# Slot one-hots for the MoE gather merged across both expert choices, plus the order of the xs row writes and one PE filler matmul

A Trainium2 kernel in raw Bass, reviewed for correctness before it was run.

## The reference

~~~python
import jax, jax.numpy as jnp
from jax import lax
import numpy as np
D_MODEL = 1024
BATCH = 1
SEQ = 256
DEPTH = 2
N_META = 16
N_A_LAYERS = DEPTH // 2
N_B_LAYERS = DEPTH - N_A_LAYERS
M_HEADS = 4
M_DV = D_MODEL // M_HEADS
M_DK = M_DV // 2
M_CHUNK = 64
GATE_CAP = 15.0
M_PROJ = 2 * M_HEADS * M_DK + 2 * D_MODEL + 2 * M_HEADS
F_HEADS = 16
F_HD = D_MODEL // F_HEADS
Q_BLOCK = 128
N_GROUPS = 4
EXP_PER_GROUP = 4
N_EXPERTS = N_GROUPS * EXP_PER_GROUP
TOP_K_IN_GROUP = 2
D_EXPERT = D_MODEL // 4
EPS = 1e-6
NEG = -1e30
kernel_name = "mlstm_fox_yoco_hmoe_trunk"
def rmsnorm(x, g):
    xf = x.astype(jnp.float32)
    y = xf * lax.rsqrt(jnp.mean(xf * xf, axis=-1, keepdims=True) + EPS)
    return (y * g.astype(jnp.float32)).astype(x.dtype)
def _heads(t, n, d):
    b, l = t.shape[:2]
    return t.reshape(b, l, n, d).transpose(0, 2, 1, 3)
def mlstm_mixer(h, w_in, b_gate, g_out, w_out):
    B, L, _ = h.shape
    f32 = jnp.float32
    qk_w = M_HEADS * M_DK
    proj = h @ w_in
    q, k, v, o, gates = jnp.split(proj, [qk_w, 2 * qk_w, 2 * qk_w + D_MODEL, 2 * qk_w + 2 * D_MODEL], axis=-1)
    gates = gates.astype(f32) + b_gate.astype(f32)
    gates = GATE_CAP * jnp.tanh(gates / GATE_CAP)
    i_pre = gates[..., :M_HEADS].transpose(0, 2, 1)
    log_f = jax.nn.log_sigmoid(gates[..., M_HEADS:]).transpose(0, 2, 1)
    pad = M_CHUNK - N_META
    def pad_seq(t, val=0.0):
        return jnp.pad(t, [(0, 0), (0, 0), (pad, 0)] + [(0, 0)] * (t.ndim - 3), constant_values=val)
    q = pad_seq(_heads(q, M_HEADS, M_DK).astype(f32) * (M_DK ** -0.5))
    k = pad_seq(_heads(k, M_HEADS, M_DK).astype(f32))
    v = pad_seq(_heads(v, M_HEADS, M_DV).astype(f32))
    li = pad_seq(i_pre, NEG)
    lf = pad_seq(log_f, 0.0)
    Lp = L + pad
    NC = Lp // M_CHUNK
    def chunk(t):
        return t.reshape(t.shape[:2] + (NC, M_CHUNK) + t.shape[3:])
    q, k, v, li, lf = chunk(q), chunk(k), chunk(v), chunk(li), chunk(lf)
    b = jnp.cumsum(lf, axis=-1)
    g_tot = b[..., -1]
    a = g_tot[..., None] - b + li
    m_loc = jnp.max(a, axis=-1)
    wts = jnp.exp(a - m_loc[..., None])
    kv_loc = jnp.einsum('bhncd,bhnce->bhnde', k * wts[..., None], v)
    n_loc = jnp.einsum('bhncd,bhnc->bhnd', k, wts)
    def step(carry, inp):
        c_prev, n_prev, m_prev = carry
        g, m_l, kv_l, n_l = inp
        m_new = jnp.maximum(g + m_prev, m_l)
        s_old = jnp.exp(g + m_prev - m_new)
        s_loc = jnp.exp(m_l - m_new)
        c_new = s_old[..., None, None] * c_prev + s_loc[..., None, None] * kv_l
        n_new = s_old[..., None] * n_prev + s_loc[..., None] * n_l
        return (c_new, n_new, m_new), (c_prev, n_prev, m_prev)
    init = (jnp.zeros((B, M_HEADS, M_DK, M_DV), f32), jnp.zeros((B, M_HEADS, M_DK), f32),
            jnp.zeros((B, M_HEADS), f32))
    mv = lambda t: jnp.moveaxis(t, 2, 0)
    _, (c_st, n_st, m_st) = lax.scan(step, init, (mv(g_tot), mv(m_loc), mv(kv_loc), mv(n_loc)))
    c_st = jnp.moveaxis(c_st, 0, 2)
    n_st = jnp.moveaxis(n_st, 0, 2)
    m_st = jnp.moveaxis(m_st, 0, 2)
    causal = jnp.tril(jnp.ones((M_CHUNK, M_CHUNK), bool))
    dmat = jnp.where(causal, b[..., :, None] - b[..., None, :] + li[..., None, :], NEG)
    bq = b + m_st[..., None]
    m_t = jnp.maximum(jnp.max(dmat, axis=-1), bq)
    s_mat = jnp.einsum('bhncd,bhnsd->bhncs', q, k) * jnp.exp(dmat - m_t[..., None])
    inter = jnp.exp(bq - m_t)
    num = (jnp.einsum('bhncs,bhnse->bhnce', s_mat, v)
           + inter[..., None] * jnp.einsum('bhncd,bhnde->bhnce', q, c_st))
    den = s_mat.sum(-1) + inter * jnp.einsum('bhncd,bhnd->bhnc', q, n_st)
    hout = num / jnp.maximum(jnp.abs(den), jnp.exp(-m_t))[..., None]
    hout = hout.reshape(B, M_HEADS, Lp, M_DV)[:, :, pad:].transpose(0, 2, 1, 3)
    hout = rmsnorm(hout.astype(h.dtype), g_out)
    hout = hout * jax.nn.sigmoid(o.astype(f32)).astype(h.dtype).reshape(B, L, M_HEADS, M_DV)
    return hout.reshape(B, L, D_MODEL) @ w_out
def shared_kv(s, g_kv, w_kv, b_fg, g_k):
    h = rmsnorm(s, g_kv)
    k, v, f_pre = jnp.split(h @ w_kv, [D_MODEL, 2 * D_MODEL], axis=-1)
    k = rmsnorm(_heads(k, F_HEADS, F_HD), g_k)
    v = _heads(v, F_HEADS, F_HD)
    log_f = jax.nn.log_sigmoid(f_pre.astype(jnp.float32) + b_fg.astype(jnp.float32))
    F = jnp.cumsum(log_f, axis=1).transpose(0, 2, 1)
    return k, v, F
def fox_mixer(h, w_q, g_q, w_o, k, v, F):
    B, S, _ = h.shape
    L = k.shape[2]
    q = rmsnorm(_heads(h @ w_q, F_HEADS, F_HD), g_q) * (F_HD ** -0.5)
    nb = S // Q_BLOCK
    qb = q.reshape(B, F_HEADS, nb, Q_BLOCK, F_HD).transpose(2, 0, 1, 3, 4)
    fqb = F[:, :, N_META:].reshape(B, F_HEADS, nb, Q_BLOCK).transpose(2, 0, 1, 3)
    qpos = (N_META + jnp.arange(S, dtype=jnp.int32)).reshape(nb, Q_BLOCK)
    kpos = jnp.arange(L, dtype=jnp.int32)
    def block(args):
        qi, fi, pi = args
        s = (jnp.einsum('bhqd,bhkd->bhqk', qi, k).astype(jnp.float32)
             + fi[..., None] - F[:, :, None, :])
        s = jnp.where(kpos[None, :] <= pi[:, None], s, NEG)
        p = jax.nn.softmax(s, axis=-1).astype(v.dtype)
        return jnp.einsum('bhqk,bhkd->bhqd', p, v)
    o = lax.map(block, (qb, fqb, qpos))
    o = o.transpose(1, 0, 3, 2, 4).reshape(B, S, D_MODEL)
    return o @ w_o
def hier_moe(h, w_group, b_group, w_router, b_router, w_gate, w_up, w_down):
    shp = h.shape
    x = h.reshape(-1, D_MODEL)
    T = x.shape[0]
    f32 = jnp.float32
    gl = (x @ w_group).astype(f32) + b_group.astype(f32)
    top_g = jnp.argmax(gl, axis=-1)
    p_g = jnp.take_along_axis(jax.nn.softmax(gl, axis=-1), top_g[:, None], axis=-1)
    el = ((x @ w_router).astype(f32) + b_router.astype(f32)).reshape(T, N_GROUPS, EXP_PER_GROUP)
    el_g = jnp.take_along_axis(el, top_g[:, None, None], axis=1)[:, 0]
    top_v, top_i = lax.top_k(el_g, TOP_K_IN_GROUP)
    p_e = jax.nn.softmax(top_v, axis=-1) * p_g
    eidx = top_g[:, None] * EXP_PER_GROUP + top_i
    gates = (jax.nn.one_hot(eidx, N_EXPERTS, dtype=f32) * p_e[..., None]).sum(1).astype(x.dtype)
    y = jnp.zeros_like(x)
    for grp in range(N_GROUPS):
        sl = slice(grp * EXP_PER_GROUP, (grp + 1) * EXP_PER_GROUP)
        hg = jnp.einsum('td,edf->tef', x, w_gate[sl])
        hu = jnp.einsum('td,edf->tef', x, w_up[sl])
        act = jax.nn.silu(hg) * hu * gates[:, sl, None]
        y = y + jnp.einsum('tef,efd->td', act, w_down[sl])
    return y.reshape(shp)
def setup_inputs(seed: int = 0) -> dict:
    key = jax.random.key(seed)
    ks = jax.random.split(key, 24)
    f32 = jnp.float32
    def nrm(k, shape, fan):
        return jax.random.normal(k, shape, f32) * (fan ** -0.5)
    def gain(k, shape):
        return 1.0 + 0.02 * jax.random.normal(k, shape, f32)
    NA, NB = N_A_LAYERS, N_B_LAYERS
    kb1, kb2 = jax.random.split(ks[4])
    m_b_gate = jnp.concatenate([
        -2.0 + 0.5 * jax.random.normal(kb1, (NA, M_HEADS), f32),
        jax.random.uniform(kb2, (NA, M_HEADS), f32, 3.0, 6.0)], axis=-1)
    return {
        "x": jax.random.normal(ks[0], (BATCH, SEQ, D_MODEL), f32),
        "meta_tokens": jax.random.normal(ks[1], (N_META, D_MODEL), f32),
        "norm_mix": gain(ks[2], (DEPTH, D_MODEL)),
        "norm_ffn": gain(ks[3], (DEPTH, D_MODEL)),
        "m_w_in": nrm(ks[5], (NA, D_MODEL, M_PROJ), D_MODEL),
        "m_b_gate": m_b_gate,
        "m_g_out": gain(ks[6], (NA, M_HEADS, M_DV)),
        "m_w_out": nrm(ks[7], (NA, D_MODEL, D_MODEL), D_MODEL),
        "kv_norm": gain(ks[8], (D_MODEL,)),
        "kv_w": nrm(ks[9], (D_MODEL, 2 * D_MODEL + F_HEADS), D_MODEL),
        "kv_b_f": jax.random.uniform(ks[10], (F_HEADS,), f32, 1.0, 6.0),
        "k_norm": gain(ks[11], (F_HD,)),
        "f_w_q": nrm(ks[12], (NB, D_MODEL, D_MODEL), D_MODEL),
        "f_q_norm": gain(ks[13], (NB, F_HD)),
        "f_w_o": nrm(ks[14], (NB, D_MODEL, D_MODEL), D_MODEL),
        "moe_w_group": nrm(ks[15], (DEPTH, D_MODEL, N_GROUPS), D_MODEL),
        "moe_b_group": 0.01 * jax.random.normal(ks[16], (DEPTH, N_GROUPS), f32),
        "moe_w_router": nrm(ks[17], (DEPTH, D_MODEL, N_EXPERTS), D_MODEL),
        "moe_b_router": 0.01 * jax.random.normal(ks[18], (DEPTH, N_EXPERTS), f32),
        "moe_w_gate": nrm(ks[19], (DEPTH, N_EXPERTS, D_MODEL, D_EXPERT), D_MODEL),
        "moe_w_up": nrm(ks[20], (DEPTH, N_EXPERTS, D_MODEL, D_EXPERT), D_MODEL),
        "moe_w_down": nrm(ks[21], (DEPTH, N_EXPERTS, D_EXPERT, D_MODEL), D_EXPERT),
    }
def reference(x, meta_tokens, norm_mix, norm_ffn, m_w_in, m_b_gate, m_g_out, m_w_out,
              kv_norm, kv_w, kv_b_f, k_norm, f_w_q, f_q_norm, f_w_o,
              moe_w_group, moe_b_group, moe_w_router, moe_b_router,
              moe_w_gate, moe_w_up, moe_w_down):
    B = x.shape[0]
    meta = jnp.broadcast_to(meta_tokens[None].astype(x.dtype), (B, N_META, D_MODEL))
    h = jnp.concatenate([meta, x], axis=1)
    k_sh = v_sh = F_sh = None
    for l in range(DEPTH):
        if l < N_A_LAYERS:
            h = h + mlstm_mixer(rmsnorm(h, norm_mix[l]), m_w_in[l], m_b_gate[l], m_g_out[l], m_w_out[l])
        else:
            if l == N_A_LAYERS:
                k_sh, v_sh, F_sh = shared_kv(h, kv_norm, kv_w, kv_b_f, k_norm)
                h = h[:, N_META:]
            j = l - N_A_LAYERS
            h = h + fox_mixer(rmsnorm(h, norm_mix[l]), f_w_q[j], f_q_norm[j], f_w_o[j], k_sh, v_sh, F_sh)
        h = h + hier_moe(rmsnorm(h, norm_ffn[l]), moe_w_group[l], moe_b_group[l], moe_w_router[l],
                         moe_b_router[l], moe_w_gate[l], moe_w_up[l], moe_w_down[l])
    return h
_drawn_inputs = setup_inputs
def setup_inputs(seed=0):
    import zlib
    import numpy as np
    out = dict(_drawn_inputs(seed))
    spreads = {}
    factors = {'kv_norm': 5.565, 'k_norm': 4.201, 'f_q_norm': 7.382}
    for name, (base, spread) in spreads.items():
        noise = np.random.default_rng([zlib.crc32(name.encode()), seed]).standard_normal(out[name].shape)
        drawn = base * np.exp(spread * noise) if base else spread * noise
        out[name] = __import__('jax').numpy.asarray(drawn.astype(out[name].dtype))
    for name, factor in factors.items():
        out[name] = (out[name] * factor).astype(out[name].dtype)
    return out
~~~

## The kernel before

This version passed the check below.

Parts that the change does not touch are left out, as marked.

~~~python
import concourse.bass as bass
from concourse import mybir
from contextlib import ExitStack
F32 = mybir.dt.float32
BF16 = mybir.dt.bfloat16
I32 = mybir.dt.int32
ALU = mybir.AluOpType
ACT = mybir.ActivationFunctionType
AX = mybir.AxisListType
P = 128
D = 1024
KB = D // P
SEQ = 256
META = 16
NT = SEQ + META
EPS = 1e-6
NEG = -1e30
TILES = [(0, 128, META), (1, 128, META + 128), (2, META, 0)]
KTILES = [(0, 128, 0), (1, 128, 128), (2, META, 256)]
MH, MDK, MDV = 4, 128, 256
GATE_CAP = 15.0
FH, FHD = 16, 64
NE, NG, EPG = 16, 4, 4
FE = 256
CAP = 64
NPAIR = NE // 2
NSLOT = NE * CAP
HALF_CAP = CAP // 2
OVF_MAX = 15
HALF = D // 2
UC = 256
RING = 12
PU = 6
NXG = 3
NY = 3
LIVE = 2048.0
MIX0, MIX1, FFN0, FFN1, KVN, GOUT = 0, 8, 16, 24, 32, 40
def build(nc, io, out):
    ctx = ExitStack()
    with ctx:
        def sb(name, shape, dt=F32):
            return ctx.enter_context(nc.sbuf_tensor(name, shape, dt))
        sems = {}
        def sem(name):
            if name not in sems:
                sems[name] = ctx.enter_context(nc.semaphore(name))
# ... lines 47 to 91 left out
        comb = big[:, NY * D:NY * D + NPAIR * NT].rearrange("p (b t) -> p b t", t=NT)
        sel = big[:, 0:6 * 256].bitcast(BF16).rearrange("p (c t s) -> p c t s", c=2, t=3)
        ident = sb("ident", [P, P])
        identb = sb("identb", [P, P], BF16)
# ... lines 96 to 104 left out
        iota_i = big[:, D:D + 256].bitcast(I32)
        iota_f = sb("iota_f", [P, 256])
        s_cols = sb("s_cols", [P, NPAIR])
        kcol = sb("kcol", [P, OVF_MAX])
# ... lines 109 to 125 left out
        RW, RC = 33, 32
# ... lines 127 to 149 left out
        t4 = sb("t4", [P, 3, 4])
        t4b = sb("t4b", [P, 3, 4])
        og = sb("og", [P, 3, NG])
        rank = rt[:, 348:408].rearrange("p (t g e) -> p t g e", t=3, g=NG + 1)
        beats = colT[0][:, 0:240]
        v12 = sb("v12", [P, 2, 3, 1])
        pg = sb("pg", [P, 3, 1])
        ex = sb("ex", [P, 3, 1])
        dn = sb("dn", [P, 3, 1])
        dv = sb("dv", [P, 3, 1])
        t16 = rt[:, 0:96].rearrange("p (c t e) -> p c t e", c=2, t=3)
        e12 = rt[:, 96:192].rearrange("p (c t e) -> p c t e", c=2, t=3)
        eall = sb("eall", [P, 3, NE], BF16)
        mk = rt[:, 192:240].rearrange("p (t e) -> p t e", t=3)
        slots = rt[:, 240:288].rearrange("p (t e) -> p t e", t=3)
        tok4 = sb("tok4", [P, 4, 3])
        row4 = colT[0][0:32 + MH, :]
        idx = sb("idx", [P, NPAIR], I32)
        posc = colT[1][:, 128:128 + 4 * NE]
        nov4 = colT[1][:, 192:192 + 4 * NE].rearrange("p (e r) -> p e r", r=4)
        nov = sb("nov", [P, NE])
        over = sb("over", [P, 2, NE])
        bef = sb("bef", [P, NE])
        idk = ctmp[0:1, 0:OVF_MAX * NE].rearrange("p (k e) -> p k e", e=NE)
        idf = sb("idf", [1, OVF_MAX])
        ktot = sb("ktot", [1, 1])
        tbl = sb("tbl", [1, 1 + OVF_MAX], I32)
        ovs = sb("ovs", [P, 2, 3])
        oidx = sb("oidx", [P, 1], I32)
        osel = rsB[:, 0:192].bitcast(BF16).rearrange("p (c t s) -> p c t s", c=2, t=3)
        oselp = [ctmp[:, i * CAP:(i + 1) * CAP] for i in range(3)]
        ocomb = comb[:, 0, :]
        bank = [ctx.enter_context(nc.psum_tensor(f"bank{i}", [P, 512], F32)) for i in range(8)]
        xs = [nc.dram_tensor(f"xs{l}", [n_, D], F32, kind="Internal").ap() for l, n_ in ((0, NT), (1, SEQ))]
        cs_dram = nc.dram_tensor("cs_dram", [FH, NT], F32, kind="Internal").ap()
        PH = {"q0": 4, "k0": 4, "v0": 8, "o0": 8, "out0": 8, "kqv1": 24, "out1": 8}
        PHASES = ["q0", "k0", "v0", "o0", "out0", "kqv1", "out1"]
# ... lines 187 to 192 left out
        U_MOE = [U_FIRST["out0"] + 4, U_FIRST["out1"] + 4]
        w_in, kv_w = io["m_w_in"][0], io["kv_w"]
        SRC = {"q0": [(w_in, 0)], "k0": [(w_in, 512)], "v0": [(w_in, 1024)], "o0": [(w_in, 2048)],
               "out0": [(io["m_w_out"][0], 0)], "kqv1": [(kv_w, 0), (io["f_w_q"][0], 0), (kv_w, D)],
               "out1": [(io["f_w_o"][0], 0)]}
        def unit_of(ph, c):
            turns = len(SRC[ph])
            j, kind = divmod(c, turns)
            return U_FIRST[ph] + turns * (j // 2) + kind, j % 2
        def unit(s):
            return ring[:, s % RING, :].rearrange("p (k c) -> p k c", c=UC)
        def beside(l, b, par):
            return (l, b, par) == (1, 2, 0)
        BESIDE = list(range(U_MOE[1] + 2 * PU, U_MOE[1] + 2 * PU + 2)) + [U_MOE[1] + 2 * PU + 4]
        def unit_flat(s):
            if s in BESIDE:
                return (hxT[:, 0, 0:2 * D], hxT[:, 1, 0:2 * D], tok_flat[:, 0:2 * D])[BESIDE.index(s)]
            return ring[:, s % RING, :]
        def unit_gate_up(g, q):
            if g in BESIDE:
                return hxT[:, 0:2, q * FE:(q + 1) * FE]
            return ring[:, g % RING:g % RING + 2, q * FE:(q + 1) * FE]
        def unit_down(s):
            if s in BESIDE:
                return unit_flat(s).rearrange("p (f d) -> p f d", d=D)
            return ring[:, s % RING, :].rearrange("p (f d) -> p f d", d=D)
        def expert_units(l, b, par):
            s = U_MOE[l] + PU * b
            return s + 2 * par, s + 2 * par + 1, s + 4 + par
        def arrived(s):
            if s in BESIDE:
                return sem("beside_arrived"), 16 * len(BESIDE)
            left_out = sum(1 for o in BESIDE if o < s and o % RING == s % RING)
            return sem(f"unit_arrived{s % RING}"), 16 * (s // RING + 1 - left_out)
        TR = ["vt0"]
        ORDER = {"proj": PHASES, "tr": TR}
        def before(kind, ph):
            return sum(PH.get(p, 8) for p in ORDER[kind][:ORDER[kind].index(ph)])
        def done(kind, ph, n):
            return sem(f"{kind}_done"), before(kind, ph) + n
        def read(kind, ph, b, n):
            return sem(f"{kind}_read{b}"), before(kind, ph) // 2 + n
        def wait_bank(pe, kind, ph, j):
            if before(kind, ph) + j >= 2:
                pe.wait_ge(*read(kind, ph, j % 2, j // 2))
        LAYER0 = {"xs_written": 48, "rows_made": 2, "gather_issued": 1, "idx_ready": 4, "tx_done": 16, "ktot_ready": 1, "lgT_ready": 1, "lg_tr":
                  1, "rs_ffn": 1, "xr_tr": 6, "soft_in": 2, "soft_exp": 2, "xr_read":
                  1, "lg_read": 1, "bc_mm": 4, "bc_ready": 4, "xT_read": 8, "xT_read0": 9, "gu_done": 8, "silu_done": 8,
                  "act_ready": 8, "down_done": 16, "y_read0": 8, "y_read1": 8, "eall_ready": 1, "pos_mm": 1,
                  "sel_ready": 5, "idx_mm": 4, "tok4_ready": 1, "row4_mm": 1, "row4_ready": 1, "at_done": 8,
                  "at_read": 8, "comb_ready": 8, "c_done": 64, "x_in0": 48, "x_in_late": 16, "x_in1": 48, "x_in2": 32}
        def in_layer(name, l, n):
            return sem(name), l * LAYER0[name] + n
        def alone(eng):
            eng.sem_inc(sem("wait_holder"), 1)
        def tiles_of(l):
            return TILES[:3 - l], (NT, SEQ)[l], (0, META)[l]
        UNITS = [(1, 0), (1, 1), (0, 0), (0, 1)]
        OP, OD = 7, 9
        block = ctx.enter_context(nc.Block())
        @block.sync
        def _(sp):
            def slot_is_free(s):
                if s in BESIDE:
                    sp.wait_ge(*in_layer("xr_tr", 1, 4))
                    sp.wait_ge(*in_layer("x_in_late", 1, 16))
                    if s == BESIDE[2]:
                        sp.wait_ge(*in_layer("xs_written", 1, 32))
                    return
                old = s - RING
                if old in BESIDE:
# ... lines 264 to 290 left out
            def load_moe(l):
# ... lines 292 to 294 left out
                            slot_is_free(s)
                            sp.dma_start(unit_flat(s), w[l, 2 * b + par, :, :].rearrange("(p k) c -> p (k c)", k=KB)) \
                                .then_inc(arrived(s)[0], 16)
                def down(b, pars=(0, 1)):
                    for par in pars:
                        s = expert_units(l, b, par)[2]
                        slot_is_free(s)
                        sp.dma_start(unit_flat(s),
                                     io["moe_w_down"][l, 2 * b + par, :, :].rearrange("(p f) d -> p (f d)", f=2)) \
                            .then_inc(arrived(s)[0], 16)
                for b in (0, 1):
                    gate_up(b)
                for b in (0, 1):
                    down(b)
                tiles, n, off = tiles_of(l)
                for t, rows, c0 in tiles[0:1] + tiles[2:] + tiles[1:2]:
                    if t == 2:
                        sp.wait_ge(sem("meta_made"), 3)
                    else:
                        sp.wait_ge(*in_layer("rows_made", l, t + 1))
                    r0 = (META, META + P, 0)[t] - off
                    sp.dma_start(xs[l][r0:r0 + rows, :], tok[0:rows, t, :]).then_inc(sem("xs_written"), 16)
                if l == 1:
                    gate_up(2, (0,))
                    down(2, (0,))
                for b in range(2, NPAIR):
                    gate_up(b, [par for par in (0, 1) if not beside(l, b, par)])
                    if b >= 3:
                        down(b - 1, [par for par in (0, 1) if not beside(l, b - 1, par)])
                down(NPAIR - 1)
            def overflow(l):
# ... lines 326 to 384 left out
        def _(pool):
# ... lines 386 to 392 left out
            settle()
            pool.affine_select(out=ident[:, :], in_=ident[:, :], compare_op=ALU.not_equal, fill=1.0, base=0,
                               pattern=[[-1, P]], channel_multiplier=1).then_inc(sem("consts_made"), 1)
            const(pool.memset(mask_st[:, :], 0.0))
# ... lines 397 to 408 left out
            const(pool.memset(base4t[:, :, :], 0.0))
            const(pool.iota(iota_i[:, :], pattern=[[1, 256]], base=0, channel_multiplier=0))
            settle()
            const(pool.affine_select(out=negsel[:, :, :], in_=negsel[:, :, :], compare_op=ALU.not_equal, fill=-1.0,
                                     base=0, pattern=[[-1, MH], [0, P]], channel_multiplier=1))
            const(pool.affine_select(out=mask_st[:, :], in_=mask_st[:, :], compare_op=ALU.is_ge, fill=NEG, base=0,
                                     pattern=[[1, NT]], channel_multiplier=-1))
            const(pool.affine_select(out=sel4[0:MH, :, :], in_=sel4[0:MH, :, :], compare_op=ALU.not_equal, fill=1.0,
                                     base=0, pattern=[[-1, MH], [0, P]], channel_multiplier=1))
            const(pool.affine_select(out=pair_ones[:, 0:64], in_=pair_ones[:, 0:64], compare_op=ALU.is_ge, fill=0.0,
                                     base=63, pattern=[[0, 64]], channel_multiplier=-1))
            const(pool.affine_select(out=pair_ones[:, 64:P], in_=pair_ones[:, 64:P], compare_op=ALU.is_ge, fill=0.0,
                                     base=-64, pattern=[[0, 64]], channel_multiplier=1))
            const(pool.affine_select(out=mask_ts[:, :], in_=mask_ts[:, :], compare_op=ALU.is_ge, fill=NEG, base=0,
                                     pattern=[[-1, P]], channel_multiplier=1))
            const(pool.affine_select(out=mask_w[:, META:META + P], in_=mask_w[:, META:META + P], compare_op=ALU.is_ge,
                                     fill=NEG, base=0, pattern=[[-1, P]], channel_multiplier=1))
            const(pool.affine_select(out=upper[:, :], in_=upper[:, :], compare_op=ALU.is_gt, fill=0.0, base=0,
                                     pattern=[[1, P]], channel_multiplier=-1))
# ... lines 428 to 762 left out
        def _(dve):
# ... lines 764 to 801 left out
            dve.wait_ge(sem("gate_rows_act"), 1)
            link(dve.tensor_scalar(row_g, row_g, 1.0, None, ALU.add))
            link(dve.reciprocal(row_g, row_g))
            dve.tensor_scalar(row_g, row_g, -2 * GATE_CAP, GATE_CAP, ALU.mult, ALU.add).then_inc(sem("gate_rows_dve"), 1)
# ... lines 806 to 870 left out
            def add_out(l):
                c0 = META * l
                for j in range(8):
                    dve.wait_ge(*done("proj", f"out{l}", j + 1))
                    dve.tensor_tensor(hT[:, j, c0:NT], hT[:, j, c0:NT], bank[j % 2][:, 0:NT - c0], ALU.add) \
                        .then_inc(sem(f"proj_read{j % 2}"), 1)
            def row_of_slot(l, b, c0, c1, part):
                dve.wait_ge(*in_layer("idx_mm", l, part))
                dve.tensor_scalar(idx[:, c0:c1], bank[b][:, c0:c1], float(META * (1 - l)), None, ALU.add) \
                    .then_inc(sem("idx_ready"), 1)
            def route(l):
# ... lines 882 to 884 left out
                def groups(ap):
                    return ap.rearrange("p t (g j) -> p t g j", g=NG)
                gl, el = lg[:, 0:nt, 0:NG], lg[:, 0:nt, NG:NG + NE]
                t4n, t4bn, dnn, gmn, pgn, exn, dvn = [a[:, 0:nt, :] for a in (t4, t4b, dn, gm, pg, ex, dv)]
# ... lines 889 to 898 left out
                    ins = dve.scalar_tensor_tensor(lg[:, t, :], bank[3][:, t * RW:t * RW + NG + NE], rs[:, t:t + 1],
                                                   b_rt[:, l, :], ALU.mult, ALU.add)
                ins.then_inc(sem("lg_read"), 1)
                dve.wait_ge(*in_layer("lg_read", l, 1))
                link(dve.tensor_tensor(bt, fives.unsqueeze(2).to_broadcast(each), fives.unsqueeze(3).to_broadcast(each),
                                       ALU.subtract))
                link(dve.tensor_tensor(bt, bt, tie[:, :, :].unsqueeze(1).to_broadcast(each), ALU.is_gt))
                link(dve.tensor_reduce(rk5, bt, AX.X, ALU.add))
                link(dve.tensor_scalar(og[:, 0:nt, :], rank[:, 0:nt, 0, :], 0.0, None, ALU.is_equal))
                dve.scalar_tensor_tensor(groups(eall[:, 0:nt, :]), rk, 2.0, ogb, ALU.is_lt, ALU.mult) \
                    .then_inc(sem("eall_ready"), 1)
                for c in (0, 1):
                    ins = dve.scalar_tensor_tensor(groups(e12[:, c, 0:nt, :]), rk, float(c), ogb, ALU.is_equal, ALU.mult)
                link(ins)
                def one_hot(c0, base, w):
                    for c in (0, 1):
                        for t, rows, _ in tiles:
                            ins = dve.tensor_scalar(sel[0:rows, c, t, c0:c0 + w], iota_f[0:rows, 0:w], float(base),
                                                    tok4[0:rows, c, t:t + 1], ALU.add, ALU.is_equal)
                    ins.then_inc(sem("sel_ready"), 1)
                dve.wait_ge(*in_layer("pos_mm", l, 1))
                raw = bank[2][:, 0:nt * NE].rearrange("p (t e) -> p t e", e=NE)
                share = [P, nt, 2, CAP]
                first = sel[:, 0, 0:nt, 0:P].rearrange("p t (e s) -> p t e s", e=2)
                link(dve.tensor_tensor(first, iota_f[:, 0:P].rearrange("p (e s) -> p e s", e=2).unsqueeze(1).to_broadcast(share),
                                       raw[:, :, 0:2].unsqueeze(3).to_broadcast(share), ALU.is_equal))
                dve.tensor_tensor(first, first, eall[:, 0:nt, 0:2].unsqueeze(3).to_broadcast(share), ALU.mult) \
                    .then_inc(sem("sel_ready"), 1)
                lim = lim16[:, :].unsqueeze(1).to_broadcast(bc16) if l == 0 else lim16t[:, :, :]
                link(dve.tensor_tensor(mk[:, 0:nt, :], raw, lim, ALU.is_lt))
                link(dve.tensor_tensor(slots[:, 0:nt, :], mk[:, 0:nt, :], raw, ALU.mult))
                both = [P, 2, nt, NE]
                link(dve.tensor_tensor(t16[:, :, 0:nt, :], slots[:, 0:nt, :].unsqueeze(1).to_broadcast(both),
                                       e12[:, :, 0:nt, :], ALU.mult))
                row_of_slot(l, 0, 0, 1, 1)
                link(dve.tensor_reduce(tok4[:, 0:2, 0:nt], t16[:, :, 0:nt, :], AX.X, ALU.add))
                link(dve.tensor_reduce(gmn, gl, AX.X, ALU.max))
                dve.tensor_tensor(t4n, gl, gmn.to_broadcast(bc3), ALU.subtract).then_inc(sem("soft_in"), 1)
                link(dve.tensor_tensor(t16[:, :, 0:nt, :], el.unsqueeze(1).to_broadcast(both), e12[:, :, 0:nt, :], ALU.mult))
                link(dve.tensor_reduce(v12[:, :, 0:nt, 0], t16[:, :, 0:nt, :], AX.X, ALU.add))
                dve.tensor_tensor(dvn, v12[:, 1, 0:nt, :], v12[:, 0, 0:nt, :], ALU.subtract).then_inc(sem("soft_in"), 1)
                dve.wait_ge(*in_layer("gather_issued", l, 1))
                one_hot(P, P, P)
                row_of_slot(l, 1, 1, 2, 2)
                one_hot(2 * P, 2 * P, 2 * P)
                dve.wait_ge(*in_layer("soft_exp", l, 1))
                link(dve.tensor_reduce(pgn, t4bn, AX.X, ALU.add))
                link(dve.reciprocal(pgn, pgn))
                dve.wait_ge(*in_layer("soft_exp", l, 2))
                link(dve.tensor_scalar(dnn, exn, 1.0, None, ALU.add))
                link(dve.reciprocal(dnn, dnn))
                link(dve.tensor_tensor(tok4[:, 2, 0:nt].unsqueeze(2), dnn, pgn, ALU.mult))
                dve.tensor_tensor(tok4[:, 3, 0:nt].unsqueeze(2), tok4[:, 2, 0:nt].unsqueeze(2), exn, ALU.mult) \
                    .then_inc(sem("tok4_ready"), 1)
            def moe(l):
                tiles, n, off = tiles_of(l)
                nt = len(tiles)
                per = 8 if l == 0 else 4
                if l == 0:
                    for half in (0, 1):
                        dve.wait_ge(sem("xr_tr"), half + 1)
                        dve.tensor_copy(tok_q[0:META, 2, :, half * P // 2:(half + 1) * P // 2],
                                        bank[half][0:META, :].rearrange("p (c q) -> p q c", q=KB)) \
                            .then_inc(sem("meta_made"), 1)
                route(l)
                def one_hot_late(c0, base):
                    for c in (0, 1):
                        for t, rows, _ in tiles:
                            ins = dve.tensor_scalar(sel[0:rows, c, t, c0:c0 + 256], iota_f[0:rows, :], float(base),
                                                    tok4[0:rows, c, t:t + 1], ALU.add, ALU.is_equal)
                    ins.then_inc(sem("sel_ready"), 1)
                def x_evac(b):
                    dve.wait_ge(*in_layer("tx_done", l, 2 * b + 1))
                    if b >= 2:
                        dve.wait_ge(*in_layer("gu_done", l, b - 1))
                    w = 2 if b == 0 else 4
                    for q in range(0, 4, w):
                        dve.tensor_tensor(xgT[b % 2][:, q:q + w, :], bank[0][:, q * P:(q + w) * P].rearrange("p (q s) -> p q s", q=w),
                                          gains_x[:, l, q:q + w].unsqueeze(2).to_broadcast([P, w, P]), ALU.mult) \
                            .then_inc(sem("xT_read0"), 1)
                def combine_weights(b):
                    if b == 0:
                        dve.wait_ge(*in_layer("bc_ready", l, 4))
                    place = (s_cols, s_colst)[l][:, b:b + 1]
                    dve.scalar_tensor_tensor(ctmp[:, 0:n], bc4[:, 0, 0:n], place, bc4[:, 2, 0:n],
                                             ALU.is_equal, ALU.mult)
                    link(dve.scalar_tensor_tensor(comb[:, b, 0:n], bc4[:, 1, 0:n], place, bc4[:, 3, 0:n],
                                                  ALU.is_equal, ALU.mult))
                    link(dve.tensor_tensor(comb[:, b, 0:n], comb[:, b, 0:n], ctmp[:, 0:n], ALU.add))
                    dve.sem_inc(sem("comb_ready"), 1)
# ... lines 989 to 1004 left out
                    dve.tensor_copy(yb[b % NY][:, 0:HALF], bank[2][:, :]).then_inc(sem("y_read0"), 1)
                def add_combined(b):
                    for i in range(8):
                        dve.wait_ge(sem("c_done"), 8 * b + i + 1)
                        dve.tensor_tensor(hT[:, i, :], hT[:, i, :], bank[4 + i % 4][:, 0:NT], ALU.add) \
                            .then_inc(sem("hadd0"), 1)
                def further_rounds():
                    dve.wait_ge(*in_layer("idx_ready", l, 4))
                    link(dve.tensor_reduce(nov[:, :], nov4[:, :, :], AX.X, ALU.add))
                    link(dve.tensor_tensor_scan(bef[:, :], ones16[:, :], nov[:, :], 0.0, ALU.mult, ALU.add))
                    dve.tensor_copy(tbl[0:1, 0:1], bef[0:1, NE - 1:NE]).then_inc(sem("ktot_ready"), 1)
                x_evac(0)
                row_of_slot(l, 3, 2, 4, 3)
                dve.wait_ge(*in_layer("row4_mm", l, 1))
                dve.tensor_copy(row4[:, 0:n], bank[3][0:32 + MH, 0:n]).then_inc(sem("row4_ready"), 1)
                one_hot_late(0, 512)
                one_hot_late(256, 768)
                x_evac(1)
                for b in range(NPAIR):
                    if b >= 2:
                        combine_weights(b)
                    act_mul(b)
                    if b >= 1:
                        y_evac(b - 1)
                        if b + 1 < NPAIR:
                            x_evac(b + 1)
                    actT_evac(b)
                    if b == 0:
                        dve.tensor_copy(posc[:, 0:nt * NE], bank[2][:, 0:nt * NE])
                        if l == 0:
                            count = bank[2][:, 3 * NE:4 * NE]
                        else:
                            link(dve.tensor_scalar(over[:, :, :], bank[2][:, 2 * NE:4 * NE].rearrange("p (t e) -> p t e", t=2),
                                                   -float(HALF_CAP), 0.0, ALU.add, ALU.max))
                            link(dve.scalar_tensor_tensor(nov[:, :], over[:, 0, :], float(CAP), over[:, 1, :], ALU.add,
                                                          ALU.add))
                            count = nov[:, :]
# ... lines 1042 to 1056 left out
                with dve.If(k_n > 0):
# ... lines 1058 to 1064 left out
                    dve.wait_ge(sem(f"ov_s{l}"), 2)
                    dve.tensor_scalar(tbl[0:1, 1:1 + OVF_MAX], idf[:, :], float(NE - 1), None, ALU.min) \
                        .then_inc(sem(f"ov_s{l}"), 1)
                    dve.tensor_tensor(bef[:, :], bef[:, :], nov[:, :], ALU.subtract)
# ... lines 1069 to 1076 left out
                    dve.scalar_tensor_tensor(slots[:, 0:nt, :], bef[:, :].unsqueeze(1).to_broadcast([P, nt, NE]),
                                             float(CAP), slots[:, 0:nt, :], ALU.mult, ALU.add) \
                        .then_inc(sem(f"ov_s{l}"), 1)
                    dve.wait_ge(sem(f"ov_s{l}"), 7)
# ... lines 1081 to 1089 left out
                    with dve.Fori(1, OVF_MAX + 1) as k:
                        with dve.If(k_n >= k):
# ... lines 1092 to 1097 left out
                            for c in (0, 1):
                                for t, rows, _ in tiles:
                                    ins = dve.tensor_scalar(osel[0:rows, c, t, :], iota_f[0:rows, 0:CAP],
                                                            ovs[0:rows, c, t:t + 1], None, ALU.is_equal)
                            ins.then_inc(od, 1)
                            pe_did(1)
                            dve.tensor_scalar(oidx[0:CAP, :], bank[0][0:CAP, 0:1], float(META - off), None, ALU.add) \
                                .then_inc(od, 1)
                            pe_did(2)
# ... lines 1107 to 1115 left out
                            for t, rows, _ in tiles:
                                dve.tensor_scalar(oselp[t][0:rows, :], osel[0:rows, 0, t, :], tok4[0:rows, 2, t:t + 1],
                                                  None, ALU.mult)
                            dve.tensor_copy(haT[0][:, :, 0:CAP],
                                            bank[0][:, 0:2 * CAP].rearrange("p (f s) -> p f s", f=2)).then_inc(od, 1)
                            after(5)
                            for t, rows, _ in tiles:
                                ins = dve.scalar_tensor_tensor(oselp[t][0:rows, :], osel[0:rows, 1, t, :],
                                                               tok4[0:rows, 3, t:t + 1], oselp[t][0:rows, :],
                                                               ALU.mult, ALU.add)
                            ins.then_inc(od, 1)
# ... lines 1127 to 1129 left out
                            dve.tensor_copy(ocomb[0:CAP, 0:n], bank[1][0:CAP, 0:n]).then_inc(od, 1)
                            for part in (0, 1):
                                pe_did(6 + part)
                                if part == 1:
                                    dve.tensor_scalar(ovs[:, :, 0:nt], ovs[:, :, 0:nt], -float(CAP), None, ALU.add)
                                if l == 0:
                                    for i in range(4):
# ... lines 1137 to 1244 left out
        def _(pe):
            def project(ph, c, x, n, x_ready=None, k0=0, k1=KB):
                s, half = unit_of(ph, c)
                if k0 == 0:
# ... lines 1249 to 1396 left out
            def moe(l):
# ... lines 1398 to 1416 left out
                stream_rows(*tiles[1])
                base = (base4, base4t)[l]
                pe.matmul(bank[2][:, 0:4 * NE], onesb[0:1, :], base[0:1, :, :].rearrange("p t e -> p (t e)"), start=True,
                          stop=False, skip_group_check=True)
                def keep_busy(n_):
                    for _ in range(n_):
                        pe.matmul(bank[3][:, 2 * P:4 * P], ones_f[:, :], iota_f[:, :], start=True, stop=True)
                pe.wait_ge(*in_layer("lg_read", l, 1))
                keep_busy(2)
                pe.wait_ge(*in_layer("eall_ready", l, 1))
                if l == 0:
                    terms = [(t, q, onesb) for t in (0, 1, 2, 3) for q in range(min(t, nt))]
                    terms += [(t, t, upper) for t in (0, 1, 2)]
                else:
                    terms = [(0, 0, upper), (1, 1, upper), (2, 0, onesb), (3, 1, onesb)]
                for t in (0, 1, 2, 3):
                    mine = [(q, lhs) for to, q, lhs in terms if to == t]
                    for m, (q, lhs) in enumerate(mine):
                        kr = tiles[q][1]
                        ins = pe.matmul(bank[2][:, t * NE:(t + 1) * NE], lhs[0:kr, :], eall[0:kr, q, :],
                                        start=False, stop=(m == len(mine) - 1), skip_group_check=True)
                ins.then_inc(sem("pos_mm"), 1)
                def rows_of_slots(part, b, blocks):
                    pe.wait_ge(*in_layer("sel_ready", l, part))
                    terms = [(c, t, rows) for c in ((0,) if part == 1 else (0, 1)) for t, rows, _ in tiles]
                    for i in blocks:
                        for m, (c, t, rows) in enumerate(terms):
                            ins = pe.matmul(bank[b][:, i:i + 1], sel[0:rows, c, t, (i % 4) * P:(i % 4 + 1) * P],
                                            tcol[0:rows, t:t + 1], start=(m == 0), stop=(m == len(terms) - 1))
                    ins.then_inc(sem("idx_mm"), 1)
                keep_busy(4)
                if l == 0:
                    pe.wait_ge(*in_layer("xr_read", l, 1))
                    pe.wait_ge(sem("meta_made"), 2)
                rows_of_slots(1, 0, (0,))
                keep_busy(6)
                rows_of_slots(2, 1, (1,))
                keep_busy(5)
                def tokens_to_rows():
                    pe.wait_ge(*in_layer("tok4_ready", l, 1))
                    for t, rows, c0 in tiles:
                        pe.transpose(bank[3][0:MH, c0 - off:c0 - off + rows], tok4[0:rows, :, t], ident[0:rows, 0:rows])
                        ins = pe.matmul(bank[3][32:32 + MH, c0 - off:c0 - off + rows], tok4[0:rows, :, t],
                                        ident[0:rows, 0:rows], start=True, stop=True)
                    ins.then_inc(sem("row4_mm"), 1)
# ... lines 1462 to 1469 left out
                def half_bank(b, half):
                    return 4 if b == 0 and half == 1 else 0
                def rows_to_cols(b, half):
                    if half == 0:
# ... lines 1474 to 1521 left out
                def down(b):
# ... lines 1523 to 1531 left out
                    for half in (0, 1):
# ... lines 1533 to 1542 left out
                        ins.then_inc(sem("down_done"), 1)
                def combine(b, part):
                    pe.wait_ge(*in_layer(f"y_read{part}", l, b + 1))
                    if part == 0:
                        pe.wait_ge(*in_layer("comb_ready", l, b + 1))
                    y = yb[b % NY]
                    for i in range(part * per // 2, (part + 1) * per // 2):
                        if l == 0:
                            if 8 * b + i >= 4:
                                pe.wait_ge(sem("hadd0"), 8 * b + i - 3)
                            ins = pe.matmul(bank[4 + i % 4][:, 0:n], y[:, i * P:(i + 1) * P], comb[:, b, 0:n],
                                            start=True, stop=True)
                        else:
                            half, t = divmod(i, 2)
                            s = slice(CAP * t, CAP * (t + 1))
                            ins = pe.matmul(bank[4 + 2 * t + half][:, :], comb[s, b, t * P:(t + 1) * P],
                                            y[s, half * HALF:(half + 1) * HALF], start=(b == 0), stop=(b == NPAIR - 1))
                        ins.then_inc(sem("c_done"), 1)
                rows_to_cols(0, 0)
                keep_busy(2)
                for b in range(NPAIR):
                    gate_up(b)
                    if b >= 1:
                        down(b - 1)
                    if b == 0:
                        rows_to_cols(1, 1)
                        spread_rows(0, 2)
                        act_tr(0)
                        spread_rows(2, 4)
                        continue
                    if b + 1 < NPAIR:
                        rows_to_cols(b + 1, 0)
                    act_tr(b)
                    if b >= 1:
                        combine(b - 1, 0)
# ... lines 1578 to 1588 left out
                with pe.If(k_n > 0):
                    with pe.Fori(1, OVF_MAX + 1) as k:
                        with pe.If(k_n >= k):
# ... lines 1592 to 1594 left out
                            dve_did(1)
                            terms = [(c, t, rows) for c in (0, 1) for t, rows, _ in tiles]
                            for m, (c, t, rows) in enumerate(terms):
                                ins = pe.matmul(bank[0][0:CAP, 0:1], osel[0:rows, c, t, :], tcol[0:rows, t:t + 1],
                                                start=(m == 0), stop=(m == len(terms) - 1))
                            ins.then_inc(op, 1)
                            dve_did(2)
# ... lines 1602 to 1629 left out
                            ins.then_inc(op, 1)
                            for part in (0, 1):
                                dve_did(7 + part)
                                if l == 0:
                                    for i in range(4):
                                        c = 4 * part + i
                                        ins = pe.matmul(bank[4 + i][:, 0:n], yb[0][0:CAP, c * P:(c + 1) * P],
                                                        ocomb[0:CAP, 0:n], start=True, stop=True)
                                else:
                                    for half in (0, 1):
                                        ins = pe.matmul(bank[4 + 2 * part + half][:, :],
                                                        ocomb[0:CAP, part * P:(part + 1) * P],
                                                        yb[0][0:CAP, half * HALF:(half + 1) * HALF], start=False, stop=True,
                                                        skip_group_check=True)
# ... lines 1644 to 1755 left out
_INS = ["x", "meta_tokens", "norm_mix", "norm_ffn", "m_w_in", "m_b_gate", "m_g_out", "m_w_out", "kv_norm", "kv_w",
        "kv_b_f", "k_norm", "f_w_q", "f_q_norm", "f_w_o", "moe_w_group", "moe_b_group", "moe_w_router",
        "moe_b_router", "moe_w_gate", "moe_w_up", "moe_w_down"]
def kernel(**inputs):
# ... lines 1760 to 1764 left out
    for name in _INS:
        a = np.ascontiguousarray(inputs[name])
        arrays["in_" + name] = a
        io[name] = nc.dram_tensor("in_" + name, a.shape, mybir.dt.from_np(a.dtype), kind="ExternalInput").ap()
    out = nc.dram_tensor("out_0", (1, SEQ, D), F32, kind="ExternalOutput").ap()
# ... lines 1770 to 1773 left out
~~~

## The change

The gather index of each expert slot comes from matmuls of one-hot token-to-slot matrices against the token numbers. The vector engine now folds the first-choice and second-choice one-hots into `sel[:, 1]` with one `scalar_tensor_tensor` per tile, using the second slot shifted by the base in `place2`. TensorE then needs half as many matmuls per slot block, block 0 (part 1) apart. The early and late one-hot helpers become one function returned by `route`, the rows of `xs` go out in tile order, and one filler matmul is dropped.

~~~diff
--- before.py
+++ after.py
@@ -161,8 +161,9 @@
         e12 = rt[:, 96:192].rearrange("p (c t e) -> p c t e", c=2, t=3)
         eall = sb("eall", [P, 3, NE], BF16)
         mk = rt[:, 192:240].rearrange("p (t e) -> p t e", t=3)
         slots = rt[:, 240:288].rearrange("p (t e) -> p t e", t=3)
+        place2 = sb("place2", [P, 3])
         tok4 = sb("tok4", [P, 4, 3])
         row4 = colT[0][0:32 + MH, :]
         idx = sb("idx", [P, NPAIR], I32)
         posc = colT[1][:, 128:128 + 4 * NE]
@@ -306,9 +307,9 @@
                     gate_up(b)
                 for b in (0, 1):
                     down(b)
                 tiles, n, off = tiles_of(l)
-                for t, rows, c0 in tiles[0:1] + tiles[2:] + tiles[1:2]:
+                for t, rows, c0 in tiles:
                     if t == 2:
                         sp.wait_ge(sem("meta_made"), 3)
                     else:
                         sp.wait_ge(*in_layer("rows_made", l, t + 1))
@@ -910,12 +911,16 @@
                 for c in (0, 1):
                     ins = dve.scalar_tensor_tensor(groups(e12[:, c, 0:nt, :]), rk, float(c), ogb, ALU.is_equal, ALU.mult)
                 link(ins)
                 def one_hot(c0, base, w):
-                    for c in (0, 1):
-                        for t, rows, _ in tiles:
-                            ins = dve.tensor_scalar(sel[0:rows, c, t, c0:c0 + w], iota_f[0:rows, 0:w], float(base),
-                                                    tok4[0:rows, c, t:t + 1], ALU.add, ALU.is_equal)
+                    for t, rows, _ in tiles:
+                        dve.tensor_scalar(sel[0:rows, 0, t, c0:c0 + w], iota_f[0:rows, 0:w], float(base),
+                                          tok4[0:rows, 0, t:t + 1], ALU.add, ALU.is_equal)
+                    link(dve.tensor_scalar(place2[:, 0:nt], tok4[:, 1, 0:nt], -float(base), None, ALU.add))
+                    for t, rows, _ in tiles:
+                        ins = dve.scalar_tensor_tensor(sel[0:rows, 1, t, c0:c0 + w], iota_f[0:rows, 0:w],
+                                                       place2[0:rows, t:t + 1], sel[0:rows, 0, t, c0:c0 + w],
+                                                       ALU.is_equal, ALU.add)
                     ins.then_inc(sem("sel_ready"), 1)
                 dve.wait_ge(*in_layer("pos_mm", l, 1))
                 raw = bank[2][:, 0:nt * NE].rearrange("p (t e) -> p t e", e=NE)
                 share = [P, nt, 2, CAP]
@@ -949,8 +954,9 @@
                 link(dve.reciprocal(dnn, dnn))
                 link(dve.tensor_tensor(tok4[:, 2, 0:nt].unsqueeze(2), dnn, pgn, ALU.mult))
                 dve.tensor_tensor(tok4[:, 3, 0:nt].unsqueeze(2), tok4[:, 2, 0:nt].unsqueeze(2), exn, ALU.mult) \
                     .then_inc(sem("tok4_ready"), 1)
+                return one_hot
             def moe(l):
                 tiles, n, off = tiles_of(l)
                 nt = len(tiles)
                 per = 8 if l == 0 else 4
@@ -959,15 +965,9 @@
                         dve.wait_ge(sem("xr_tr"), half + 1)
                         dve.tensor_copy(tok_q[0:META, 2, :, half * P // 2:(half + 1) * P // 2],
                                         bank[half][0:META, :].rearrange("p (c q) -> p q c", q=KB)) \
                             .then_inc(sem("meta_made"), 1)
-                route(l)
-                def one_hot_late(c0, base):
-                    for c in (0, 1):
-                        for t, rows, _ in tiles:
-                            ins = dve.tensor_scalar(sel[0:rows, c, t, c0:c0 + 256], iota_f[0:rows, :], float(base),
-                                                    tok4[0:rows, c, t:t + 1], ALU.add, ALU.is_equal)
-                    ins.then_inc(sem("sel_ready"), 1)
+                one_hot = route(l)
                 def x_evac(b):
                     dve.wait_ge(*in_layer("tx_done", l, 2 * b + 1))
                     if b >= 2:
                         dve.wait_ge(*in_layer("gu_done", l, b - 1))
@@ -1016,10 +1016,10 @@
                 x_evac(0)
                 row_of_slot(l, 3, 2, 4, 3)
                 dve.wait_ge(*in_layer("row4_mm", l, 1))
                 dve.tensor_copy(row4[:, 0:n], bank[3][0:32 + MH, 0:n]).then_inc(sem("row4_ready"), 1)
-                one_hot_late(0, 512)
-                one_hot_late(256, 768)
+                one_hot(0, 512, 256)
+                one_hot(256, 768, 256)
                 x_evac(1)
                 for b in range(NPAIR):
                     if b >= 2:
                         combine_weights(b)
@@ -1437,9 +1437,9 @@
                                         start=False, stop=(m == len(mine) - 1), skip_group_check=True)
                 ins.then_inc(sem("pos_mm"), 1)
                 def rows_of_slots(part, b, blocks):
                     pe.wait_ge(*in_layer("sel_ready", l, part))
-                    terms = [(c, t, rows) for c in ((0,) if part == 1 else (0, 1)) for t, rows, _ in tiles]
+                    terms = [(0 if part == 1 else 1, t, rows) for t, rows, _ in tiles]
                     for i in blocks:
                         for m, (c, t, rows) in enumerate(terms):
                             ins = pe.matmul(bank[b][:, i:i + 1], sel[0:rows, c, t, (i % 4) * P:(i % 4 + 1) * P],
                                             tcol[0:rows, t:t + 1], start=(m == 0), stop=(m == len(terms) - 1))
@@ -1558,9 +1558,9 @@
                             ins = pe.matmul(bank[4 + 2 * t + half][:, :], comb[s, b, t * P:(t + 1) * P],
                                             y[s, half * HALF:(half + 1) * HALF], start=(b == 0), stop=(b == NPAIR - 1))
                         ins.then_inc(sem("c_done"), 1)
                 rows_to_cols(0, 0)
-                keep_busy(2)
+                keep_busy(1)
                 for b in range(NPAIR):
                     gate_up(b)
                     if b >= 1:
                         down(b - 1)
~~~

## The check

The check is the build for the chip, then a run in the instruction-level simulator with its race detector on. The run must end, and the outputs must be finite and agree with the reference within bounds. The ways it can end:

A. it passes
B. a data race: two accesses to the same memory (SBUF, PSUM or DRAM) that nothing orders, a PSUM bank conflict among them
C. a semaphore race: a wait that different increments can meet, or an increment or clear that is not ordered with a wait and can change what the wait sees
D. deadlock or hang: instructions wait on each other for ever, whether the build finds the cycle, the simulator stops, or the run times out
E. NaN or inf turns up in an output or on the way
F. wrong values: finite, but they differ from the reference by more than the check allows
G. a read of memory that was never written or still holds another tile's data, or an access out of bounds
H. the build refuses the kernel: no space, an operand or instruction that the hardware rules do not allow, or a check of the builder such as low-precision accumulation
I. the chip stops the program with an error

## The review, before the run

**Same-engine order inside `one_hot`.** Three `tensor_scalar` ops write `sel[.., 0, t, ..]`. Then `link(dve.tensor_scalar(place2...))` runs, and then the `scalar_tensor_tensor` ops read both results. A link on a later DVE instruction already covers earlier ones in code that passed: the `e12` loop ends in `link(ins)` on the last `c` only, and `ctmp` is read after a link on the `comb` op that follows it. Both read-after-writes are closed.

**Reuse of `place2`, the place that deserves the least trust.** There are four calls per layer.
- Call 1 to call 2: `row_of_slot(l, 1, 1, 2, 2)` waits for `idx_mm` 2, which follows `sel_ready` 2. Ordered.
- Call 2 to call 3: linked reduces and reciprocals lie between. Ordered.
- Call 3 to call 4: `one_hot(0, 512, 256)` and `one_hot(256, 768, 256)` are adjacent. The second overwrites `place2` with no wait after the first call's readers. This is write-after-read on one in-order engine, with three `tensor_scalar` ops between. The reads start first and a later write cannot pass them. It fails only if the race detector demands a semaphore for this hazard too.

**`sel` against TensorE.**
- Columns 0:256 are rewritten after `idx_mm` 1 and 2.
- Columns 256:512 are rewritten by call 4 after `row_of_slot(l, 3, 2, 4, 3)` has waited for `idx_mm` 3.
- Call 4 and the readers of call 3 use disjoint columns (256:512 and 0:256).

**Counts.** `sel_ready` gets one from `first` and four from `one_hot`, which is 5 and matches `LAYER0`. The `idx_mm` and `idx_ready` counts do not change.

**Values.**
- `(iota == slot2 - base) + (iota + base == slot1)` is a sum of two one-hots. Dropped choices have slot 0 through `mk`, and every base is at least 128, so they match nothing.
- A token's two live slots belong to different experts, so each cell is 0 or 1, exact in bf16. All integers are far below 2^24.
- The matmul over `c = 1` equals the old sum over both `c`.
- Part 1 still reads `c = 0`, where `first` already holds both choices through `eall`.
- The overflow path uses `osel`, which keeps its two planes.

**Uninitialised reads.** `place2[:, 0:nt]` reads all 128 partitions of `tok4[:, 1, 0:nt]`. The linked `tensor_reduce` writes all of them, from compare masks times `raw`, whose matmuls have M = 128. The consumers slice `0:rows`.

**PSUM groups.** Each column still opens with `start=(m == 0)` and stops on its last term. There are now three terms in layer 0 and two in layer 1. A later column's start clears only bits of finished columns.

**`keep_busy(1)`.** This removes one matmul into `bank[3][:, 2 * P:4 * P]`. It carries no semaphore and nothing reads its result, so it removes an access and adds none.

**xs order.** Only layer 0 changes, because layer 1 has two tiles in the same order. SP now waits for `rows_made` 2 before `meta_made` 3. A deadlock would need tile 1's rows to depend on the meta row's DMA. The meta copies depend on `xr_tr` and the shown waits make no such link. Three DMAs share `xs_written`. The visible wait takes the full layer-1 count (48 + 32), so a permutation cannot upset it.

**Build.** `scalar_tensor_tensor` with mixed fp32 and bf16 inputs already exists for `oselp`. All operands start at partition 0, which avoids the start-quadrant hang that the Trainium skill's page "VectorE: DVE Perf Modes" describes. The final `ALU.add` writes bf16 but is elementwise, not an accumulation. `place2` costs 12 bytes per partition. SBUF looks tight given the aliasing, yet many tiles this small stand alone. `iota_f` is 256 wide, so `w = 256` fits. The closure sees `tiles` and `nt` of `route`.

Chances: A 0.77, B 0.10, C 0.02, D 0.03, E 0.01, F 0.02, G 0.01, H 0.03, I 0.01.

Forecast: A.

## The result

The version failed with a data race.

~~~text
RaceCondition: Single-core race (core 0)
WRITE(place2) without proper synchronization with prior op READ(place2) which is DVE instruction #174, but this WRITE is only synchronized with DVE instructions through #173.
Prior Instruction I-1841 : DVE TensorScalarPtr wait:S[dve_chain]>=36 out=[dt.bfloat16@big_set+1536:[[12288, 128], [1, 256]]] in=[dt.float32@iota_f_set:[[256, 128], [1, 256]], dt.float32@place2_set:[[3, 128], [1, 1]], dt.bfloat16@big_set:[[12288, 128], [1, 256]]] op0=AluOpType.is_equal reverse0=False op1=AluOpType.add reverse1=False apply_transpose=False is_tensor_scalar_addr=False is_scalar_tensor_tensor=True is_tensor_tensor_scan=False negate_second_output=False 
Current Instruction I-1847 : DVE TensorScalarPtr out=[dt.float32@place2_set:[[3, 128], [1, 3]]] in=[dt.float32@tok4_set+3:[[12, 128], [1, 3]], -768] op0=AluOpType.add reverse0=False op1=AluOpType.bypass reverse1=False apply_transpose=False is_tensor_scalar_addr=False is_scalar_tensor_tensor=False is_tensor_tensor_scan=False negate_second_output=False  update:S[dve_chain]++1
~~~

## The repair

A later version passed the same check. Against the failing version:

~~~diff
--- before.py
+++ after.py
@@ -156,19 +156,19 @@
         pg = sb("pg", [P, 3, 1])
         ex = sb("ex", [P, 3, 1])
         dn = sb("dn", [P, 3, 1])
         dv = sb("dv", [P, 3, 1])
         t16 = rt[:, 0:96].rearrange("p (c t e) -> p c t e", c=2, t=3)
         e12 = rt[:, 96:192].rearrange("p (c t e) -> p c t e", c=2, t=3)
         eall = sb("eall", [P, 3, NE], BF16)
         mk = rt[:, 192:240].rearrange("p (t e) -> p t e", t=3)
         slots = rt[:, 240:288].rearrange("p (t e) -> p t e", t=3)
-        place2 = sb("place2", [P, 3])
+        place2 = sb("place2", [P, 4, 3])
         tok4 = sb("tok4", [P, 4, 3])
         row4 = colT[0][0:32 + MH, :]
         idx = sb("idx", [P, NPAIR], I32)
         posc = colT[1][:, 128:128 + 4 * NE]
         nov4 = colT[1][:, 192:192 + 4 * NE].rearrange("p (e r) -> p e r", r=4)
         nov = sb("nov", [P, NE])
         over = sb("over", [P, 2, NE])
         bef = sb("bef", [P, NE])
         idk = ctmp[0:1, 0:OVF_MAX * NE].rearrange("p (k e) -> p k e", e=NE)
@@ -905,26 +905,26 @@
                                        ALU.subtract))
                 link(dve.tensor_tensor(bt, bt, tie[:, :, :].unsqueeze(1).to_broadcast(each), ALU.is_gt))
                 link(dve.tensor_reduce(rk5, bt, AX.X, ALU.add))
                 link(dve.tensor_scalar(og[:, 0:nt, :], rank[:, 0:nt, 0, :], 0.0, None, ALU.is_equal))
                 dve.scalar_tensor_tensor(groups(eall[:, 0:nt, :]), rk, 2.0, ogb, ALU.is_lt, ALU.mult) \
                     .then_inc(sem("eall_ready"), 1)
                 for c in (0, 1):
                     ins = dve.scalar_tensor_tensor(groups(e12[:, c, 0:nt, :]), rk, float(c), ogb, ALU.is_equal, ALU.mult)
                 link(ins)
-                def one_hot(c0, base, w):
+                def one_hot(part, c0, base, w):
                     for t, rows, _ in tiles:
                         dve.tensor_scalar(sel[0:rows, 0, t, c0:c0 + w], iota_f[0:rows, 0:w], float(base),
                                           tok4[0:rows, 0, t:t + 1], ALU.add, ALU.is_equal)
-                    link(dve.tensor_scalar(place2[:, 0:nt], tok4[:, 1, 0:nt], -float(base), None, ALU.add))
+                    link(dve.tensor_scalar(place2[:, part - 2, 0:nt], tok4[:, 1, 0:nt], -float(base), None, ALU.add))
                     for t, rows, _ in tiles:
                         ins = dve.scalar_tensor_tensor(sel[0:rows, 1, t, c0:c0 + w], iota_f[0:rows, 0:w],
-                                                       place2[0:rows, t:t + 1], sel[0:rows, 0, t, c0:c0 + w],
+                                                       place2[0:rows, part - 2, t:t + 1], sel[0:rows, 0, t, c0:c0 + w],
                                                        ALU.is_equal, ALU.add)
                     ins.then_inc(sem("sel_ready"), 1)
                 dve.wait_ge(*in_layer("pos_mm", l, 1))
                 raw = bank[2][:, 0:nt * NE].rearrange("p (t e) -> p t e", e=NE)
                 share = [P, nt, 2, CAP]
                 first = sel[:, 0, 0:nt, 0:P].rearrange("p t (e s) -> p t e s", e=2)
                 link(dve.tensor_tensor(first, iota_f[:, 0:P].rearrange("p (e s) -> p e s", e=2).unsqueeze(1).to_broadcast(share),
                                        raw[:, :, 0:2].unsqueeze(3).to_broadcast(share), ALU.is_equal))
                 dve.tensor_tensor(first, first, eall[:, 0:nt, 0:2].unsqueeze(3).to_broadcast(share), ALU.mult) \
@@ -937,21 +937,21 @@
                                        e12[:, :, 0:nt, :], ALU.mult))
                 row_of_slot(l, 0, 0, 1, 1)
                 link(dve.tensor_reduce(tok4[:, 0:2, 0:nt], t16[:, :, 0:nt, :], AX.X, ALU.add))
                 link(dve.tensor_reduce(gmn, gl, AX.X, ALU.max))
                 dve.tensor_tensor(t4n, gl, gmn.to_broadcast(bc3), ALU.subtract).then_inc(sem("soft_in"), 1)
                 link(dve.tensor_tensor(t16[:, :, 0:nt, :], el.unsqueeze(1).to_broadcast(both), e12[:, :, 0:nt, :], ALU.mult))
                 link(dve.tensor_reduce(v12[:, :, 0:nt, 0], t16[:, :, 0:nt, :], AX.X, ALU.add))
                 dve.tensor_tensor(dvn, v12[:, 1, 0:nt, :], v12[:, 0, 0:nt, :], ALU.subtract).then_inc(sem("soft_in"), 1)
                 dve.wait_ge(*in_layer("gather_issued", l, 1))
-                one_hot(P, P, P)
+                one_hot(2, P, P, P)
                 row_of_slot(l, 1, 1, 2, 2)
-                one_hot(2 * P, 2 * P, 2 * P)
+                one_hot(3, 2 * P, 2 * P, 2 * P)
                 dve.wait_ge(*in_layer("soft_exp", l, 1))
                 link(dve.tensor_reduce(pgn, t4bn, AX.X, ALU.add))
                 link(dve.reciprocal(pgn, pgn))
                 dve.wait_ge(*in_layer("soft_exp", l, 2))
                 link(dve.tensor_scalar(dnn, exn, 1.0, None, ALU.add))
                 link(dve.reciprocal(dnn, dnn))
                 link(dve.tensor_tensor(tok4[:, 2, 0:nt].unsqueeze(2), dnn, pgn, ALU.mult))
                 dve.tensor_tensor(tok4[:, 3, 0:nt].unsqueeze(2), tok4[:, 2, 0:nt].unsqueeze(2), exn, ALU.mult) \
                     .then_inc(sem("tok4_ready"), 1)
@@ -1011,20 +1011,20 @@
                 def further_rounds():
                     dve.wait_ge(*in_layer("idx_ready", l, 4))
                     link(dve.tensor_reduce(nov[:, :], nov4[:, :, :], AX.X, ALU.add))
                     link(dve.tensor_tensor_scan(bef[:, :], ones16[:, :], nov[:, :], 0.0, ALU.mult, ALU.add))
                     dve.tensor_copy(tbl[0:1, 0:1], bef[0:1, NE - 1:NE]).then_inc(sem("ktot_ready"), 1)
                 x_evac(0)
                 row_of_slot(l, 3, 2, 4, 3)
                 dve.wait_ge(*in_layer("row4_mm", l, 1))
                 dve.tensor_copy(row4[:, 0:n], bank[3][0:32 + MH, 0:n]).then_inc(sem("row4_ready"), 1)
-                one_hot(0, 512, 256)
-                one_hot(256, 768, 256)
+                one_hot(4, 0, 512, 256)
+                one_hot(5, 256, 768, 256)
                 x_evac(1)
                 for b in range(NPAIR):
                     if b >= 2:
                         combine_weights(b)
                     act_mul(b)
                     if b >= 1:
                         y_evac(b - 1)
                         if b + 1 < NPAIR:
                             x_evac(b + 1)
~~~

## Which parts matter

Each of these was run through the same check:

- only the part of the repair at lines 165 to 165 (from `place2 = sb("place2", [P, 3])`) of the failing version: was refused by the build ("AssertionError: tensor_scalar free size mismatch: AP[0] has 9 elements per partition, AP[1] has 3 elements per partition /   line 1144, in _: moe(0) /   line 969, in moe: one_hot = route(l)")
- the repair without its part at lines 165 to 165 (from `place2 = sb("place2", [P, 3])`) of the failing version: was refused by the build ("IndexError: too many indices for AP: access pattern is 2-dimensional, but 3 were indexed /   line 1144, in _: moe(0) /   line 969, in moe: one_hot = route(l)")
- the repair without its part at lines 918 to 921 (from `link(dve.tensor_scalar(place2[:, 0:nt], tok4[:, 1, 0:nt], -float(base)`) of the failing version: was refused by the build ("AssertionError: tensor_scalar free size mismatch: AP[0] has 9 elements per partition, AP[1] has 3 elements per partition /   line 1144, in _: moe(0) /   line 969, in moe: one_hot = route(l)")

## Why

**The fault.** `one_hot` keeps its shifted second slot in one scratch, `place2 = sb("place2", [P, 3])`, and every call overwrites it. Two calls stand next to each other, with no DVE wait between the first call's readers and the second call's write:

`one_hot(0, 512, 256)`
`one_hot(256, 768, 256)`

**Reading the message.**
- The prior instruction I-1841 writes `big_set+1536` with 256 columns. `sel` holds 2 x 3 x 512 bf16 values per partition, so 1536 is `c = 1, t = 0, s = 0`. That makes it the first `scalar_tensor_tensor` of `one_hot(0, 512, 256)`, reading `place2[0:rows, 0:1]`.
- The current instruction I-1847 reads `tok4_set+3`, which is `tok4[:, 1, ...]`, adds -768 and writes three columns of `place2`. That makes it the `place2` write of `one_hot(256, 768, 256)`. Three columns mean `nt = 3`, so this is layer 0.

**Order of events.**
1. The first call writes `place2` under `link`.
2. Its first reader is DVE instruction #174, which carries `wait:S[dve_chain]>=36`. That wait proves completion only through #173, by code order the linked `place2` write.
3. The readers for t = 1 and t = 2 follow, then the second call's three `tensor_scalar` writes into `sel[.., 0, t, 256:512]`. The six steps from I-1841 to I-1847 match this count.
4. I-1847 shows an `update:S[dve_chain]++1` and no wait.

The write is therefore "only synchronized with DVE instructions through #173", while its readers start at #174. This is a write after read on one engine, and the detector does not take issue order as synchronization. `link` on the `place2` write orders it before its own readers. It does not order the write after the readers of the previous contents. The readers' only signal is `ins.then_inc(sem("sel_ready"), 1)`, and DVE does not wait on it before the second call.

The two earlier reuses were not reported.
- `row_of_slot(l, 1, 1, 2, 2)` waits for `idx_mm`, which follows `sel_ready` from the first call.
- Linked instructions lie between the second call and the third.

The old helpers had no such hazard. Both calls only read `tok4` and `iota_f`, and they wrote disjoint columns of `sel`.

**The repair.** `place2` becomes `[P, 4, 3]`. The write and the read use `place2[:, part - 2, ...]`, and the four calls pass parts 2, 3, 4 and 5. Within a layer no call overwrites what another reads, so parts 4 and 5 part the reported pair. The conflict itself is gone, so this is a cure and not a way round the check.

The shape, the indexing, the new parameter and the call sites form one edit. The three partial runs show this for the shape and the indexing, and nothing more. The shape alone, the repair without the shape, and the repair without the indexing were all refused by the build, on sizes or dimensions. None of them reached the race detector.

The `xs` write order, the halved `terms` in `rows_of_slots` and `keep_busy(1)` are left unchanged by the repair, and the repaired version passed. They have nothing to do with the fault.

**Not settled.** Four slices may be more than needed, since separating only the last two calls would remove the reported pair (not run). A `dve.wait_ge(*in_layer("sel_ready", l, 4))` before the last call should also order it, because `first` and three calls give four increments, at the price of a stall (not run). Layer 1 runs the same two calls, but the one message printed is for layer 0.

## On a chip

Harm on a chip looks unlikely but is not settled. In layer 0 three DVE instructions stand between the nearest reader of `place2` and the overwrite (two in layer 1), on an in-order engine. The Trainium skill's page "VectorE: DVE Perf Modes" measures stale data between consecutive DVE instructions for a read right after a write, gone with one op in between, and it shows no measurement of a write by one instruction after a read by an earlier one.

## The review in hindsight

The review found the exact place. It named "Reuse of `place2`, the place that deserves the least trust" and singled out "Call 3 to call 4". It then closed the suspicion with "The reads start first and a later write cannot pass them. It fails only if the race detector demands a semaphore for this hazard too." It left that condition unchecked, gave B 0.10 and forecast A.

The assumption was that in-order issue counts as ordering for the detector. The code shown argued against leaning on that. DVE waits on its own work in many places, for example `dve.wait_ge(*in_layer("lg_read", l, 1))` right after the DVE instruction that raises it. The scratch `t16` shows the same pattern as `place2`, handled safely: its reader `link(dve.tensor_reduce(tok4[:, 0:2, 0:nt], t16[:, :, 0:nt, :], AX.X, ALU.add))` is linked before `t16` is written again.

Asking which wait covers the last reader of `place2` would have given an empty answer for the last pair of calls. The review asked that question of calls 1 to 2 and 2 to 3 and answered it with a wait and with links. For the third pair it accepted program order instead.

The remaining checks agree with the repair, which left all the other changes in place and passed.

## What to carry to other kernels

When a helper gains a scratch buffer and is called more than once, check every adjacent pair of calls for a wait that covers the last reader before the next write. A link on the write orders it before the readers that follow, but does not order it after the readers that came before. This race detector reports a write after read between two VectorE compute instructions even with other compute instructions between, when no wait or explicit drain covers the reader, so program order does not close the question. Giving each call its own slice removes the hazard between those calls without adding a wait; a slice that is used again later, as in the next layer, still needs the same check.
